# A change to a kernel

A Trainium2 kernel in raw Bass. Each change is traced through the code before it is run; then its result is given, and at the end why.

## The inputs

From the reference program:

~~~python
D_MODEL = 1024
BATCH = 1
SEQ = 256
DEPTH = 2
HEAD_DIM = 64
Q_BLOCK = 128
ROPE_THETA = 10000.0
NORM_EPS = 1e-6
A_HEADS = 8
A_KV_HEADS = 2
IDX_HEADS = 4
IDX_DIM = 64
DSA_TOPK = 256
B_HEADS = 8
B_KV_HEADS = 2
SWA_WINDOW = 128
C_HEADS = 8
C_KV_HEADS = 2
CMP_STRIDE = 16
CMP_LEN = 2 * CMP_STRIDE
CMP_HIDDEN = 128
SLC_BLOCK = 64
SLC_TOPN = 16
NSA_WINDOW = 512
D_HEADS = 8
Q_LORA = 256
KV_LORA = 128
NOPE_DIM = 64
ROPE_DIM = 32
V_DIM = 64
N_EVEN = (DEPTH + 1) // 2
N_ODD = DEPTH // 2
AB_SPLITS = (A_HEADS * HEAD_DIM, A_KV_HEADS * HEAD_DIM, A_KV_HEADS * HEAD_DIM, IDX_HEADS * IDX_DIM, IDX_DIM, IDX_HEADS, A_HEADS * HEAD_DIM, B_HEADS * HEAD_DIM, B_KV_HEADS * HEAD_DIM, B_KV_HEADS * HEAD_DIM, B_HEADS * HEAD_DIM)
AB_COLS = sum(AB_SPLITS)
AB_WIDTH = (A_HEADS + B_HEADS) * HEAD_DIM
CD_SPLITS = (C_HEADS * HEAD_DIM,) + (C_KV_HEADS * HEAD_DIM,) * 6 + (C_HEADS * 3, C_HEADS * HEAD_DIM, Q_LORA, KV_LORA, ROPE_DIM, D_HEADS * V_DIM)
DEPTH_2 = 1
N_MOD = 6
def setup_inputs(seed=0):
    out = dict(first_inputs(seed))
    for name, value in second_inputs(seed + 1).items():
        if name != "x":
            out[name + "_2"] = value
    return out
def setup_inputs(seed=0):
    import zlib
    import numpy as np
    out = dict(_drawn_inputs(seed))
    spreads = {}
    factors = {'a_qk_norm': 8.0,
     'a_kidx_norm': 3.982,
     'b_qk_norm': 8.0,
     'b_sinks': 64.0,
     'cd_norm': 4.69,
     'c_q_norm': 8.0,
     'c_k_norm': 8.0,
     'c_cmp_pe': 4.367,
     'd_q_lat_norm': 8.0,
     'd_kv_lat_norm': 7.853,
     'd_nope_norm': 8.0,
     'd_rope_norm': 8.0,
     'norm1_g_2': 40.739,
     'lambda_q1_2': 8.0,
     'lambda_k1_2': 8.0,
     'lambda_q2_2': 3.318,
     'lambda_k2_2': 8.0,
     'subln_g_2': 200.0,
     'pool_scale_2': 4.389,
     'norm2_g_2': 24.718,
     'b_router_group_2': 44.443,
     'b_router_expert_2': 48.363,
     'final_g_2': 25.505}
    for name, (base, spread) in spreads.items():
        noise = np.random.default_rng([zlib.crc32(name.encode()), seed]).standard_normal(out[name].shape)
        drawn = base * np.exp(spread * noise) if base else spread * noise
        out[name] = jnp.asarray(drawn.astype(out[name].dtype))
    for name, factor in factors.items():
        out[name] = (out[name] * factor).astype(out[name].dtype)
    return out
~~~

## The kernel

This version passes the check below. Parts that the changes do not touch are left out, as marked.

~~~python
import math
from contextlib import ExitStack
import numpy as np
import concourse.bass as bass
from concourse import mybir
P = 128
D = 1024
SEQ = 256
NT = SEQ // P
KD = D // P
HD = 64
NEG = -1.0e30
# ... lines 13 to 16 left out
NE = 32
FC = 4
CAP = 32
QUADS = NE // 4
SLOTS = 6
SLOT = 4096
# ... lines 23 to 42 left out
CONST_SIZES = [("ident", P), ("cos64", NT * 64), ("sin64", NT * 64), ("cos32", NT * 32), ("sin32", NT * 32),
# ... lines 44 to 57 left out
UNITS = ([("B", g, t) for t in range(NT) for g in range(2)] + [("A", g, t) for t in range(NT) for g in range(2)],
         [("S", g, t) for t in range(NT) for g in range(2)] + [("W", g, t) for t in range(NT) for g in range(2)],
         [("D", g, t) for t in range(NT) for g in range(2)],
         [("E", g, t) for t in range(NT) for g in range(2)])
ALL_UNITS = [u for part in UNITS for u in part]
U0 = [0, 8, 16, 20, 24]
def build(nc, x, ab_w, ab_out_w, cd_w, cmp_w1, cmp_w2, uq_w, ukv_w, cd_out_w, ada_w, ada_b, in_w, pool_mt, pool_w,
# ... lines 65 to 68 left out
    with ctx:
# ... lines 70 to 86 left out
        def upto(name, n):
            return sem(name), before_stage.get(name, 0) + n
        def sem(name):
            name = stage_of.get(name, name)
            if name not in made:
                made[name] = ctx.enter_context(nc.semaphore("s_" + name))
            return made[name]
        ring = [sb(f"ring{i}", [P, SLOT]) for i in range(SLOTS)]
        X = sb("X", [P, NT, D])
        hT = sb("hT", [P, KD, SEQ])
        Y = sb("Y", [P, NT, AB_N])
        MOD = sb("MOD", [P, 6, D])
# ... lines 99 to 106 left out
        st = sb("st", [P, 64])
        st2 = sb("st2", [P, 64])
        rs = sb("rs", [P, 64])
# ... lines 110 to 128 left out
        WT = sb("WT", [P, NT, NE])
        banks = ctx.enter_context(nc.psum_tensor("banks", [P, 8, 512], F32))
        bank = [banks[:, i, :] for i in range(8)]
        MK = sb("MK", [P, NT, NE])
        PM = sb("PM", [P, NT, NE])
        crowd = sb("crowd", [P, 1], mybir.dt.int32)
        zerob = sb("zerob", [P, 512], BF16)
        extra = sb("extra", [P, D])
# ... lines 137 to 142 left out
        ident = const("ident")
        scrA = PB[:, :, :].rearrange("p a n -> p (a n)")
        scrB = PTB[:, :, :, :].rearrange("p a b n -> p (a b n)")
        mod_flat = MOD[:, :, :].rearrange("p a n -> p (a n)")
# ... lines 147 to 149 left out
        yacc = [Y[:, t, D:2 * D] for t in range(NT)]
        hid, sig = [QT[:, 4 * i:4 * i + 4, :] for i in range(2)]
        def ada_part(c):
            return QT[:, 13:15, :] if c < 7 else hT[:, 6:8, :]
        qt_flat = QT[:, :, :].rearrange("p a n -> p (a n)")
        def part(a, n, k=1):
# ... lines 156 to 161 stand in the diff
        ones = qt_flat[:, 2688:2816]
        YE = qt_flat[:, 2816:3840]
        def spare(a):
            return Y[:, 0, 2048 + a:2304 + a].rearrange("p (t n) -> p t n", t=NT)
        SEL, SW, SWT = spare(0), spare(256), spare(512)
        chunks = []
# ... lines 168 to 183 left out
        add_cols("about", ab_out_w, D)
# ... lines 185 to 193 left out
        add_cols("cdout", cd_out_w, D)
        chunks.append(("rows", [(0, D, 1, norm_rows[:, 0:1]), (D, D, 1, norm_rows[:, 2:3])], ("final_row", 1)))
        add_cols("win", in_w, 2048)
        add_ada(10, 11)
        chunks.append(("pool", [(0, 2048, 8, pool_mt), (2048, 512, 4, pool_w), (2560, D, 1, norm_rows[:, 1:2])],
                       ("G_rows", 2)))
        add_ada(11, 12)
        add_cols("wout", out_w, D)
# ... lines 202 to 209 left out
        def weights(name):
            return ring[index[name] % SLOTS]
# ... lines 212 to 217 left out
        def eslot(j):
            return (E0 + j) % SLOTS
# ... lines 220 to 230 left out
        def expert_weight(e, s, j):
# ... lines 232 to 234 left out
            if isinstance(e, int) and e == 2 and j == 1:
                return lambda k: MOD[:, 1 + k // 2, 512 * (k % 2):512 * (k % 2) + 512]
            n = SLOT // (KD if j < 2 else FC)
            return lambda k: ring[eslot(3 * s + j)][:, n * k:n * k + n]
        def expert_landed(eng, e, s, i, j):
# ... lines 240 to 244 left out
            slot = eslot(3 * s + j)
            eng.wait_ge(*upto(f"slot{slot}", i * 16 + (loads_of[slot] + 16 - skipped)))
        def gathered_weight(e, j):
            if (e, j) == (2, 2):
                return lambda c: (X[:, 0, :], X[:, 1, :], SMB[:, KD:KD + D], extra[:, :])[c]
            if (e, j) == (3, 0):
                return lambda k: hT[:, 2 * k:2 * k + 2, :].rearrange("p a n -> p (a n)") if k < 4 else \
                    Y[:, (k - 4) // 2, D + 512 * (k % 2):D + 512 * (k % 2) + 512]
            return expert_weight(e, e % 2, j)
        def gathered_landed(eng, e, j):
            ahead = {(2, 0): ("ahead0", 32), (2, 1): ("ahead1", 16), (2, 2): ("ahead2", 48), (3, 0): ("ahead3", 32)}
            if (e, j) in ahead:
                eng.wait_ge(*upto(*ahead[e, j]))
                return
            slot = eslot(3 * (e % 2) + j)
            skipped = 1 if e >= 4 and (e % 2 == 0 or j == 0) else 0
            eng.wait_ge(*upto(f"slot{slot}", loads_of[slot] + 16 * (e // 2 + 1 - skipped)))
# ... lines 262 to 267 left out
        def _(sp):
            def load_x(t):
                sp.dma_start(X[:, t, :], x[t * P:(t + 1) * P, :]).then_inc(sem(f"ld_x{t}"), 16)
            load_x(0)
            sp.dma_start(C[:, 0:P], consts[:, 0:P]).then_inc(sem("ld_id"), 16)
            sp.dma_start(SMB[:, 0:KD], smalls[:, 0:KD]).then_inc(sem("ld_col"), 16)
            load_x(1)
            for i, (name, parts, _) in enumerate(chunks):
                if name == "abin1":
                    sp.dma_start(C[:, P:CO_N], consts[:, P:CO_N]).then_inc(sem("ld_c"), 16)
                    sp.dma_start(SMB[:, KD:SM_N], smalls[:, KD:SM_N]).then_inc(sem("ld_s"), 16)
                if i >= SLOTS:
                    s, n = chunks[i - SLOTS][2]
                    sp.wait_ge(*upto(s, n))
                for off, n, k, src in parts:
                    dst = ring[i % SLOTS][:, off:off + n].rearrange("p (k n) -> p k n", k=k)
                    sp.dma_start(dst, src).then_inc(sem(f"slot{i % SLOTS}"), 16)
                if name == "abin5":
                    sp.dma_start(mod_flat[:, 0:3584], ada_b[:, 0:3584]).then_inc(sem("ld_b"), 16)
                    sp.dma_start(RW[:, :, :], router_w.rearrange("(p k) n -> p k n", k=KD)).then_inc(sem("ld_r"), 16)
                if name == "cdout1":
                    sp.wait_ge(*upto("dq_T", 8))
                    sp.dma_start(mod_flat[:, 3584:5120], ada_b[:, 3584:5120]).then_inc(sem("ld_b"), 16)
                if name == "win0":
                    sp.wait_ge(*upto("pv", U0[3]))
                    sp.dma_start(mod_flat[:, 5120:6144], ada_b[:, 5120:6144]).then_inc(sem("ld_b"), 16)
            srcs = [lambda e: gate_w[bass.ds(e, 1), :, :].rearrange("e (p k) f -> p (e k) f", k=KD),
                    lambda e: up_w[bass.ds(e, 1), :, :].rearrange("e (p k) f -> p (e k) f", k=KD),
                    lambda e: down_w[bass.ds(e, 1), :, :].rearrange("e (p c) n -> p (e c) n", c=FC)]
            def load_expert(j, e):
                k = KD if j % 3 < 2 else FC
                sp.dma_start(ring[eslot(j)][:, :].rearrange("p (k n) -> p k n", k=k), srcs[j % 3](e))\
                  .then_inc(sem(f"slot{eslot(j)}"), 16)
            for j in range(6):
                if j == 4:
                    sp.wait_ge(*upto("pT", U0[4]))
                    sp.wait_ge(*upto("pv", U0[4]))
                    gate2 = gate_w[2:3, :, :].rearrange("e (p k) f -> p (e k) f", k=KD)
                    for half, dst in enumerate((scrA, scrB)):
                        sp.dma_start(dst.rearrange("p (k n) -> p k n", k=4), gate2[:, 4 * half:4 * half + 4, :])\
                          .then_inc(sem("ahead0"), 16)
                s, n = chunks[NFRONT - SLOTS + j][2]
                sp.wait_ge(*upto(s, n))
                load_expert(j, j // 3)
            sp.wait_ge(*upto("moe_xn", NT))
            sp.dma_start(mod_flat[:, D:5 * D].rearrange("p (k n) -> p k n", k=KD), srcs[1](2)).then_inc(sem("ahead1"), 16)
            def load_pairs(slot_free):
# ... lines 315 to 320 left out
                with sp.Fori(2, NE // 2 - 1) as i:
# ... lines 322 to 327 left out
                for j in (2, 3, 4, 5):
                    slot_free(j, NE - 4 + j // 3)
                    load_expert(j, NE - 2 + j // 3)
            def load_gathered(j, e, freed_by):
                sp.wait_ge(*upto("g_down" if j % 3 == 2 else "g_gu", freed_by + 1))
                load_expert(j, e)
            def dense_free(j, e):
                if j % 3 < 2:
                    sp.wait_ge(*upto("gu_mm", e * FC + FC))
                else:
                    sp.wait_ge(*upto("down_mm", e + 1))
            sp.wait_ge(*upto("flag", 1))
            crowded = sp.value_load(crowd[0:1, 0:1], min_val=0, max_val=1)
            with sp.If(crowded == 0):
                gate3, down2 = srcs[0](3), srcs[2](2)
                sp.wait_ge(*upto("x_in", 2))
                sp.dma_start(X[:, :, :], down2[:, 0:2, :]).then_inc(sem("ahead2"), 16)
                sp.dma_start(SMB[:, KD:KD + D].unsqueeze(1), down2[:, 2:3, :]).then_inc(sem("ahead2"), 16)
                sp.dma_start(extra[:, :].unsqueeze(1), down2[:, 3:4, :]).then_inc(sem("ahead2"), 16)
                sp.dma_start(hT_flat.rearrange("p (k n) -> p k n", k=4), gate3[:, 0:4, :]).then_inc(sem("ahead3"), 16)
                sp.dma_start(Y[:, :, D:2 * D].rearrange("p t (k n) -> p t k n", k=2),
                             gate3[:, 4:8, :].rearrange("p (t k) n -> p t k n", t=2)).then_inc(sem("ahead3"), 16)
                for j in range(3):
                    load_gathered(j, 4, 0)
                load_gathered(4, 3, 1)
# ... lines 353 to 367 stand in the diff
                 ("fin0", 0, 1), ("fin1", 1, 1)]
        ROOT = {r[0]: i + 1 for i, r in enumerate(ROOTS)}
        @block.gpsimd
        def _(pool):
            pool.memset(mhalf[:, :], -0.5).then_inc(sem("half"), 1)
            pool.wait_ge(*upto("half", 1))
            for n, (name, a, k) in enumerate(ROOTS):
                r = N_CMP if name == "kc" else P
                pool.wait_ge(*upto("ms", n + 1))
                pool.tensor_tensor(rs[0:r, a:a + k], st2[0:r, a:a + k], mhalf[0:r, a:a + k], ALU.pow)\
# ... lines 378 to 389 left out
        def _(act):
            def sumsq(src, dst, name, scratch):
                act.activation(scratch, src, ACT.Square, accum_out=dst).then_inc(sem(name), 1)
            def turned_rows(tag, t, col=None):
                act.wait_ge(*upto(tag + "_T", 2 * t + 1))
                ts = slice(t * P, (t + 1) * P)
                if col is None:
                    act.activation(hT[:, 0:4, ts], bank[4 + 2 * t][:, :].rearrange("p (k n) -> p k n", k=4), ACT.Copy)\
# ... lines 398 to 400 left out
                for k in range(4):
                    ins = act.activation(hT[:, k, ts], bank[4 + 2 * t][:, k * P:(k + 1) * P], ACT.Copy,
                                         scale=SMB[:, a + k:a + k + 1])
                ins.then_inc(sem(tag + "_Ta"), 1)
            def evac_cols(tag, total, own=None):
                for c in range(-(-total // 512)):
                    n = min(512, total - 512 * c)
                    act.wait_ge(*upto(tag + "_mm", 2 * c + 1))
                    act.activation(Y[:, 0, 512 * c:512 * c + n], bank[(2 * c) % 4][:, 0:n], ACT.Copy)\
                       .then_inc(sem(tag + "_Pa"), 1)
                    if own is not None and c >= own:
                        act.wait_ge(*upto(tag + "_Pv", c))
                        act.wait_ge(*upto(tag + "_mm", 2 * c + 2))
                        act.activation(Y[:, 1, 512 * c:512 * c + n], bank[(2 * c + 1) % 4][:, 0:n], ACT.Copy)\
                           .then_inc(sem(tag + "_Pv"), 1)
                    yield c
            def squares_of_x(name, t):
                sumsq(X[:, t, :], st[:, t:t + 1], name + "_ss", Y[:, t, D:2 * D])
            exps = [0]
            def exp_unit(u):
# ... lines 421 to 425 left out
                scale = 96 ** -0.5 if kind == "D" else 0.125
# ... lines 427 to 432 left out
            def evac_PT(u):
# ... lines 434 to 437 left out
                act.activation(PTB[:, u % 2, 0:nb, :], banks[:, 4:4 + nb, :], ACT.Copy).then_inc(sem("ptA"), 1)
            def attention(part, ada=lambda u: None, after=lambda u: None, early=lambda: None):
                lo, hi = U0[part], U0[part + 1]
# ... lines 441 to 443 left out
                for u in range(lo, hi):
                    evac_PT(u)
                    c = ada(u)
                    if c is not None:
                        act.wait_ge(*upto("ada_mm", c + 1))
                        act.activation(ada_part(c), bank[7][:, :], ACT.Copy).then_inc(sem("ada_p"), 1)
# ... lines 450 to 469 left out
            for j in range(0, 7, 2):
                act.wait_ge(*upto("abq_T", j + 1))
                n = 2 if j < 6 else 1
                act.activation(QT[:, 2 * j:2 * j + n, :], bank[4 + j % 4][:, 0:256 * n], ACT.Copy)\
# ... lines 474 to 487 left out
            def take_cd(c, t, b, how=ACT.Copy):
                act.wait_ge(*upto("cdin_mm", 2 * c + t + 1))
                act.activation(cd_columns(c, t), bank[b][:, 0:CD_WIDTHS[c]], how).then_inc(sem("cdin_Pv" if t else "cdin_Pa"), 1)
            def sum_squares(t, i, src, squares):
                act.activation(squares, src, ACT.Square, accum_out=st[:, 8 * t + i:8 * t + i + 1])
# ... lines 493 to 505 left out
            act.activation(tmp[:, 0:128], bank[5][:, 0:128], ACT.Copy).then_inc(sem("cmp_c"), 1)
# ... lines 507 to 517 left out
            for half in range(2):
                act.wait_ge(*upto("ukv_mm", half + 1))
                b3 = bank[2 + half][:, :].rearrange("p (h d) -> p h d", h=4)
                act.activation(Dk[:, 0, :].rearrange("p (h d) -> p h d", h=8)[:, 4 * half:4 * half + 4, 0:64],
                               b3[:, :, 0:64], ACT.Copy).then_inc(sem("d_a"), 1)
                act.activation(Dv[:, 0, 256 * half:256 * half + 256].rearrange("p (h d) -> p h d", h=4),
                               b3[:, :, 64:128], ACT.Copy).then_inc(sem("d_a"), 1)
# ... lines 525 to 527 left out
            act.activation(Dq[0][:, 0:512], bank[7][:, :], ACT.Copy).then_inc(sem("d_a"), 1)
            act.wait_ge(*upto("uq_mm", 2))
            for t in range(NT):
                act.activation(Dq[t][:, 512:768], bank[2][:, 256 * t:256 * t + 256], ACT.Copy).then_inc(sem("d_a"), 1)
# ... lines 532 to 543 left out
            act.activation(QT[:, 4:6, :], bank[4][:, :], ACT.Copy).then_inc(sem("cdc_Ta"), 1)
            act.wait_ge(*upto("cdc_T", 3))
            act.activation(QT[:, 2:4, :], bank[7][:, :], ACT.Copy).then_inc(sem("cdc_Ta"), 1)
# ... lines 547 to 556 left out
            def turned_compressed():
                for t in range(NT):
                    act.wait_ge(*upto("c_T", t + 1))
                    act.activation(scrB[:, P * t:P * t + P], bank[4 + t][:, 0:P], ACT.Copy).then_inc(sem("c_Ta"), 1)
# ... lines 561 to 568 left out
            for j in range(0, 8, 2):
                act.wait_ge(*upto("dq_T", j + 1))
                act.activation(QT[0:96, 2 * j:2 * j + 2, :], bank[4 + j % 4][0:96, :], ACT.Copy)\
# ... lines 572 to 583 left out
            for j in range(0, 4, 2):
                act.wait_ge(*upto("eq_T", j + 1))
                act.activation(QT[:, 2 * j:2 * j + 2, :], bank[4 + j % 4][:, :], ACT.Copy).then_inc(sem("eq_Ta"), 1)
# ... lines 587 to 600 left out
                act.activation(rt[:, t, 1, 0:4], rt[:, t, 1, 0:4], ACT.Exp, accum_out=rt[:, t, 4, 0:1]).then_inc(sem("r_ge"), 1)
            act.wait_ge(*upto("r_e", 1))
            act.activation(rt[:, :, 2, 0:8], rt[:, :, 2, 0:8], ACT.Exp).then_inc(sem("r_ee"), 1)
            def silu_gates(e, first=False):
                for c in range(FC):
                    act.wait_ge(*upto("gu_mm", e * FC + (c + 1)))
                    if c == 0 and not first:
# ... lines 608 to 614 stand in the diff
                               bank[0][:, :].rearrange("p (k n) -> p k n", k=4), ACT.Copy).then_inc(sem("g_xc"), 1)
            def gathered_silu(e):
                act.wait_ge(*upto("g_gu", e + 1))
                if e > 0:
                    act.wait_ge(*upto("g_hid", e))
                act.activation(SIG, bank[1][0:64, 0:256], ACT.Silu).then_inc(sem("g_sig"), 1)
            def take_hidden(e):
                act.wait_ge(*upto("g_ht", e + 1))
# ... lines 623 to 630 stand in the diff
                for e in range(NE):
                    gathered_silu(e)
                    if e % 4 in (1, 2) and e // 4 + 1 < QUADS:
                        take_tokens(e // 4 + 1, e % 4 - 1)
                    take_hidden(e)
                for b in range(4):
                    act.wait_ge(*upto("sums", b + 1))
                    sumsq(bank[4 + b][:, :], st[:, b:b + 1], "sum_ss", Y[:, b // 2, D + 512 * (b % 2):D + 512 * (b % 2) + 512])
            with act.Else():
                silu_gates(0, True)
                with act.Fori(1, NE) as e:
# ... lines 642 to 646 left out
        def _(v):
            count = {}
            def go(ins, name):
                ins.then_inc(sem(name), 1)
                count[name] = count.get(name, 0) + 1
# ... lines 652 to 655 left out
            def means(k, scale, rws=P, a=0, eps=EPS):
                go(v.tensor_scalar(st2[0:rws, a:a + k], st[0:rws, a:a + k], scale, eps, ALU.mult, ALU.add), "ms")
# ... lines 658 to 677 left out
            def scale_x(name, t, rows_=None):
                v.wait_ge(*upto(name + "_ss", t + 1))
                means(1, 1.0 / D, a=t)
                rooted()
                if rows_ is None:
                    go(v.tensor_scalar(Y[:, t, 0:D], X[:, t, :], rs[:, t:t + 1], None, ALU.mult), name + "_xn")
                else:
                    go(v.scalar_tensor_tensor(out=Y[:, t, 0:D], in0=Y[:, t, 0:D], scalar=rs[:, t:t + 1],
                                              in1=MOD[:, rows_[1], :], op0=ALU.mult, op1=ALU.add), name + "_xn")
            def add_x(tag, j, gate=None, scale=None):
                c, t = j // 2, j % 2
                cols = slice(512 * c, 512 * c + 512)
                v.wait_ge(*upto(tag + "_mm", j + 1))
                src = bank[j % 4][:, :]
                if gate is not None:
                    link(v.tensor_tensor(tmp[:, :], src, MOD[:, gate, cols], ALU.mult))
                    src = tmp[:, :]
                link(v.tensor_tensor(X[:, t, cols], X[:, t, cols], src, ALU.add), tag + "_x")
                if scale is not None:
                    link(v.tensor_tensor(Y[:, t, cols], X[:, t, cols], MOD[:, scale, cols], ALU.mult))
# ... lines 698 to 724 left out
            def gain_heads(z, name, runs):
                at = 0
                for i, n in enumerate(runs):
                    part, g = heads(z[:, 64 * at:64 * (at + n)], n), small(name)[:, 64 * i:64 * i + 64]
                    go(v.tensor_tensor(part, part, bc_heads(g, n), ALU.mult), "dve")
                    at += n
                v.wait_ge(*upto("dve", count["dve"]))
            def max_unit(u):
# ... lines 733 to 736 left out
                scale = 96 ** -0.5 if kind == "D" else 0.125
                b = 2 * (u % 2)
                link(v.tensor_reduce(mx[:, o].rearrange("p (g r) -> p g r", g=2),
                                     banks[:, b:b + 2, 0:2 * K].rearrange("p g (r k) -> p g r k", r=2), AX.X, ALU.max))
# ... lines 741 to 749 left out
            def post(u):
# ... lines 751 to 772 left out
                if kind == "D":
# ... lines 774 to 788 left out
            def attention(part, between=None, after=lambda u: None, early=lambda: None):
                lo, hi = U0[part], U0[part + 1]
# ... lines 791 to 800 left out
            def ada(c):
                v.wait_ge(*upto("ada_s", c + 1))
                v.wait_ge(*upto("ld_b", 16 if c < 7 else 32 if c < 10 else 48))
                cols = mod_flat[:, 512 * c:512 * c + 512]
                link(v.tensor_tensor(cols, cols, bank[7][:, :], ALU.add), "ada_v")
            def ada_rows(u):
                c = ada_during(u)
                if c is not None:
                    ada(c)
                    if c == 10:
                        arrived(v, "pool")
                        link(v.scalar_tensor_tensor(out=MOD[:, 4, :], in0=MOD[:, 4, :], scalar=1.0,
                                                    in1=weights("pool")[:, 2560:2560 + D], op0=ALU.add, op1=ALU.mult),
                             "G_rows")
            def latent_sums(t):
                v.wait_ge(*upto("d_sq", 2 * t + 2))
                sq = Dsq[:, t, 0:768].rearrange("p (h d) -> p h d", h=8)
                s0 = st[:, 24 * t:24 * t + 24]
                go(v.tensor_reduce(s0[:, 0:8], sq[:, :, 0:64], AX.X, ALU.add), "dve")
                link(v.tensor_reduce(s0[:, 8:16], sq[:, :, 64:96], AX.X, ALU.add))
                go(v.tensor_reduce(s0[:, 16:24], heads(Dsq[:, t, 768:1280], 8), AX.X, ALU.add), "dve")
                link(v.tensor_scalar(s0[:, 8:16], s0[:, 8:16], 2.0, None, ALU.mult))
                means(24, 1.0 / HD, a=24 * t)
            def latent_norm(t):
                q3, k3 = heads(Dq[t], 8), heads(Dk[:, t, :], 8)
                r0 = rs[:, 24 * t:24 * t + 24]
# ... lines 827 to 838 left out
            def heads_normed(t):
                v.wait_ge(*upto("esub_sq", t + 1))
                o = slice(4 * t, 4 * t + 4)
                link(v.tensor_reduce(st[:, o], heads(Y[:, t, 2048:2560], 4, 128), AX.X, ALU.add))
                means(4, 1.0 / 128, a=4 * t)
                rooted()
                link(v.tensor_scalar(rs[:, o], rs[:, o], 1.0 - LAMBDA_INIT, None, ALU.mult))
                z = heads(Y[:, t, 0:512], 4, 128)
                link(v.tensor_tensor(z, z, bc_dim(rs[:, o], 4, 128), ALU.mult))
# ... lines 848 to 859 left out
            go(v.tensor_copy(identb[:, :], ident), "masks")
            go(v.tensor_copy(bandcaus[:, P:2 * P], const("causal")), "masks")
            go(v.tensor_copy(bandcaus[:, 0:P], const("band")), "masks")
            go(v.tensor_reduce(own_head[:, :], ident.rearrange("p (h n) -> p h n", n=16), AX.X, ALU.add), "own_head")
# ... lines 864 to 868 left out
            for t in range(NT):
                v.wait_ge(*upto("ab_sq", t + 1))
                link(v.tensor_reduce(st[:, 21 * t:21 * t + 21], heads(scratch[t][0][:, 0:1344], 21), AX.X, ALU.add))
                means(21, 1.0 / HD, a=21 * t)
            for t in range(NT):
# ... lines 874 to 876 left out
                link(v.tensor_tensor(z, z, bc_dim(rs[:, 21 * t:21 * t + 21], 21), ALU.mult))
# ... lines 878 to 925 left out
            cmp_x = [scrB[:, 1024 * half:1024 * half + 512].rearrange("p (g n l) -> p g n l", g=2, l=16)
                     for half in range(2)]
            go(v.memset(cmp_x[1][:, :, 15, :], 0.0), "cmp_in")
            v.wait_ge(*upto("cda_T", 1))
            for half in range(2):
                for g in range(2):
                    n = 16 - half
                    go(v.tensor_tensor(cmp_x[half][:, g, 0:n, :], cin[:, g, half:16, :],
                                       pe[:, 16 * half:16 * half + 16].unsqueeze(1).to_broadcast([P, n, 16]), ALU.add),
                       "cmp_in")
            for t in range(NT):
                v.wait_ge(*upto("cd_sq", t + 1))
                s0, m0 = st[:, 8 * t:8 * t + 8], st2[:, 8 * t:8 * t + 8]
                link(v.tensor_reduce(s0[:, 3:7], heads(scrA[:, 256 * t:256 * t + 256], 4), AX.X, ALU.add))
# ... lines 940 to 942 left out
            for t in range(NT):
# ... lines 944 to 946 left out
                go(v.tensor_scalar(cq, cq, rs[:, 8 * t:8 * t + 1], None, ALU.mult), "dve")
                go(v.tensor_scalar(ck, ck, rs[:, 8 * t + 1:8 * t + 2], None, ALU.mult), "cd_lat")
            def rope_keys(t):
                r0, z = rs[:, 8 * t:8 * t + 8], Y[:, t, CD["ks"]:CD["ks"] + 256]
                link(v.tensor_tensor(heads(z, 4), heads(z, 4), bc_dim(r0[:, 3:7], 4), ALU.mult))
                for i in range(2):
                    half, g = heads(z[:, 128 * i:128 * i + 128], 2), small("gain_cd")[:, 64 * i + 64:64 * i + 128]
                    go(v.tensor_tensor(half, half, bc_heads(g, 2), ALU.mult), "dve")
# ... lines 955 to 972 left out
            def query_sums(t):
                v.wait_ge(*upto("qc_sq", t + 1))
                a = 16 + 8 * t
                link(v.tensor_reduce(st[:, a:a + 8], heads(scrA[:, 1024 + 512 * t:1536 + 512 * t], 8), AX.X, ALU.add))
                means(8, 1.0 / HD, a=a)
            def rope_queries(t):
# ... lines 979 to 981 left out
                link(v.tensor_tensor(z, z, bc_dim(rs[:, 16 + 8 * t:24 + 8 * t], 8), ALU.mult))
# ... lines 983 to 992 left out
            link(v.tensor_reduce(st[0:N_CMP, 32:34], heads(kcv[0:N_CMP, 2, :], 2), AX.X, ALU.add))
# ... lines 994 to 997 left out
            link(v.tensor_tensor(kc3, kc3, bc_dim(rs[0:N_CMP, 32:34], 2, 64, N_CMP), ALU.mult))
# ... lines 999 to 1002 left out
            for half in range(2):
                v.wait_ge(*upto("ukv_mm", half + 3))
                b3 = bank[4 + half][:, :].rearrange("p (h d) -> p h d", h=4)
                go(v.tensor_copy(heads(Dk[:, 1, :], 8)[:, 4 * half:4 * half + 4, 0:64], b3[:, :, 0:64]), "d_v")
                go(v.tensor_copy(heads(Dv[:, 1, 256 * half:256 * half + 256], 4), b3[:, :, 64:128]), "d_v")
# ... lines 1008 to 1025 left out
            def compressed_shift(t):
                s0 = st[:, 24 * t:24 * t + 24]
# ... lines 1028 to 1033 left out
                link(v.tensor_reduce(s0[:, 0:8], pc[:, :, 0:N_CMP], AX.X, ALU.max))
# ... lines 1035 to 1037 left out
            def compressed_sums(t):
                s0 = st[:, 24 * t:24 * t + 24]
# ... lines 1040 to 1044 left out
                link(v.tensor_reduce(s0[:, 8:16], pc[:, :, 0:N_CMP], AX.X, ALU.add))
# ... lines 1046 to 1049 left out
            def compressed_outputs():
                for t in range(NT):
                    compressed_sums(t)
                for t in range(NT):
                    v.wait_ge(*upto("c_pv", t + 1))
                    link(v.tensor_tensor(heads(Y[:, t, 0:512], 8), heads(bank[6 + t][:, :], 8),
                                         bc_dim(st[:, 24 * t + 16:24 * t + 24], 8), ALU.mult), "c_done")
# ... lines 1057 to 1077 left out
            link(v.scalar_tensor_tensor(out=MOD[:, 1, :], in0=MOD[:, 1, :], scalar=1.0, in1=weights("rows")[:, 0:D],
                                        op0=ALU.add, op1=ALU.mult), "G_rows")
            add_and_norm("cdout", "e1", "e1x", rows_=(1, 0))
            link(v.tensor_scalar(MOD[:, 0, :], weights("rows")[:, D:2 * D], math.sqrt(D), None, ALU.mult), "final_row")
# ... lines 1082 to 1107 left out
            def first_best(vals, n, hot, sc):
                link(v.tensor_reduce(st[:, 0:2], vals, AX.X, ALU.max))
                link(v.tensor_tensor(sc, vals, each(st[:, 0:2], n), ALU.is_equal))
                link(v.tensor_tensor(sc, sc, rank[:, 0:n].unsqueeze(1).to_broadcast([P, NT, n]), ALU.mult))
                link(v.tensor_reduce(st[:, 2:4], sc, AX.X, ALU.max))
                link(v.tensor_tensor(hot, sc, each(st[:, 2:4], n), ALU.is_equal))
# ... lines 1114 to 1118 left out
            link(v.tensor_tensor(rt[:, :, 1, 0:4], lg[:, :, 0:4], each(st[:, 0:2], 4), ALU.subtract), "r_g")
            el, masked = rt[:, :, 2, 0:8], rt[:, :, 0, 4:36].rearrange("p t (g e) -> p t g e", g=4)
            link(v.tensor_tensor(masked, masked, ghot.unsqueeze(3).to_broadcast([P, NT, 4, 8]), ALU.mult))
            link(v.tensor_reduce(el, masked.rearrange("p t g e -> p t e g"), AX.X, ALU.add))
# ... lines 1123 to 1125 left out
            link(v.tensor_tensor(el, el, each(st[:, 0:2], 8), ALU.subtract), "r_e")
# ... lines 1127 to 1136 left out
            link(v.tensor_reduce(st[:, 4:6], hot2, AX.X, ALU.add))
            link(v.tensor_tensor(st[:, 4:6], st[:, 4:6], rt[:, :, 4, 0], ALU.mult))
            link(v.reciprocal(st[:, 6:8], st[:, 4:6]))
            link(v.tensor_tensor(hot2, hot2, each(st[:, 6:8], 8), ALU.mult))
            link(by_group(WT, hot2))
            iota = const("iota")
            def add_experts(t):
                v.wait_ge(*upto("gated", 2 * t + 2))
                v.tensor_tensor(X[:, t, :], X[:, t, :], yacc[t], ALU.add).then_inc(sem("res"), 1)
            def dense_experts():
# ... lines 1147 to 1149 left out
                with v.Fori(0, NE) as e:
# ... lines 1151 to 1157 left out
                        v.scalar_tensor_tensor(out=a, in0=bank[4 + j][:, :], scalar=WT[:, t, bass.ds(e, 1)], in1=a,
                                               op0=ALU.mult, op1=ALU.add).then_inc(sem("acc"), 1)
                v.wait_ge(*upto("acc", 4 * NE))
            def quad(a, q):
                return a[:, :, 4 * q:4 * q + 4].unsqueeze(3).to_broadcast([P, NT, 4, CAP])
            def by_expert(a):
# ... lines 1164 to 1170 stand in the diff
            def spread(q):
                v.wait_ge(*upto("g_sel", q + 1))
                if q > 0:
                    v.wait_ge(*upto("g_swt", q))
                v.tensor_tensor(by_expert(SW), by_expert(SEL), quad(WT, q), ALU.mult).then_inc(sem("g_sw"), 1)
            def hidden(e):
                v.wait_ge(*upto("g_sig", e + 1))
                if e > 0:
                    v.wait_ge(*upto("g_ht", e))
                v.tensor_tensor(HID, SIG, bank[1][64:128, 0:256], ALU.mult).then_inc(sem("g_hid"), 1)
            def outputs(e):
                s = e % 4
                v.wait_ge(*upto("g_down", e + 1))
                if s == 0 and e > 0:
                    v.wait_ge(*upto("g_add", e // 4))
                for c in range(4):
                    ins = v.tensor_tensor(YE[CAP * s:CAP * s + CAP, 256 * c:256 * c + 256], bank[2][CAP * c:CAP * c + CAP, 0:256],
                                          MOD[CAP * s:CAP * s + CAP, 5, 256 * c:256 * c + 256], ALU.mult)
# ... lines 1189 to 1194 left out
            v.wait_ge(*upto("mk", 1))
            v.wait_ge(*upto("place", 3))
            link(v.scalar_tensor_tensor(out=PM[:, :, :], in0=bank[2][:, 0:2 * NE].rearrange("p (t e) -> p t e", t=NT),
                                        scalar=1.0, in1=MK[:, :, :], op0=ALU.add, op1=ALU.mult))
            link(v.tensor_scalar(PM[:, :, :], PM[:, :, :], -1.0, None, ALU.add))
            select(0)
# ... lines 1201 to 1212 stand in the diff
                            select(q + 1)
                            spread(q + 1)
                    outputs(e)
                for t in range(NT):
# ... lines 1217 to 1229 stand in the diff
                    for c in range(2):
                        cols = slice(512 * c, 512 * c + 512)
                        v.tensor_tensor(yacc[t][:, cols], yacc[t][:, cols], MOD[:, 5, cols], ALU.mult)\
                         .then_inc(sem("gated"), 1)
                    add_experts(t)
                roots[0] -= NT
                for t in range(NT):
                    v.wait_ge(*upto("fin_ss", t + 1))
# ... lines 1238 to 1244 stand in the diff
                for j, pieces in enumerate(srcs):
                    before(j)
                    if j >= 4:
                        pe.wait_ge(*upto(tag + ("_Tv" if j % 2 else "_Ta"), (j - 4) // 2 + 1))
                    at = 0
                    for src in pieces:
# ... lines 1251 to 1253 left out
                        ins = pe.transpose(bank[4 + j % 4][0:n, at:at + P], src, ident)
                        at += P
                    ins.then_inc(sem(tag + "_T"), 1)
            def turn_rows(tag, base, t):
                for half in range(2):
                    for k in range(4):
                        a = base + 4 * half + k
                        ins = pe.transpose(bank[4 + 2 * t + half][:, k * P:(k + 1) * P], Y[:, t, a:base + D:KD], ident)
# ... lines 1262 to 1286 left out
            def score_unit(u):
# ... lines 1288 to 1292 left out
                for h in (0, 2, 1, 3):
                    dst = score_of(u, h)
                    if kind == "D":
# ... lines 1296 to 1317 left out
            def value(kind, g, h, kb):
# ... lines 1319 to 1324 left out
                if kind == "D":
# ... lines 1326 to 1329 left out
            def finish_unit(u, hi, c, fill=lambda u: None):
# ... lines 1331 to 1336 left out
                for kb in range(nb):
                    for h in range(4):
                        ins = pe.transpose(bank[4 + kb][:, h * P:(h + 1) * P],
                                           PB[:, u % 2, h * K + kb * P:h * K + kb * P + P], ident)
# ... lines 1341 to 1359 left out
            def attention(part, ada=lambda u: None, fill=lambda u: None, early=lambda: None):
                lo, hi = U0[part], U0[part + 1]
# ... lines 1362 to 1411 left out
            project("about", D, first_outputs)
# ... lines 1413 to 1424 left out
            def turn_into(b, srcs, name):
                for i, src in enumerate(srcs):
                    ins = pe.transpose(bank[b][:, P * i:P * i + P], src, ident)
# ... lines 1428 to 1439 left out
            cin = [scrB[:, 1024 * half:1024 * half + 512].rearrange("p (n l) -> p n l", l=16) for half in range(2)]
            for l in range(0, 32, 2):
                half = l // 16
                for odd in range(2):
                    for i in range(2):
                        r, o = slice(64 * i, 64 * i + 64), 64 * i + 32 * odd
                        ins = pe.matmul(bank[5][o:o + 32, 0:128], cin[half][r, :, l % 16 + odd],
# ... lines 1447 to 1465 left out
            for t in range(NT):
                for half in range(2):
                    pe.matmul(bank[2 + 2 * t + half][:, :], QT[:, 8, t * P:(t + 1) * P],
                              lat[:, 1536 + 512 * half:2048 + 512 * half], start=True, stop=True)\
                      .then_inc(sem("ukv_mm"), 1)
            uq = lat[:, 0:1536].rearrange("p (k n) -> p k n", k=2)
            def latent_queries(out, t, cols):
                for k in range(2):
                    ins = pe.matmul(out, QT[:, 10 + k, t * P:(t + 1) * P], uq[:, k, cols], start=(k == 0), stop=(k == 1))
# ... lines 1475 to 1483 left out
            pe.transpose(bank[6][:, 256:256 + N_CMP], kcv[0:N_CMP, 0, :], ident[0:N_CMP, 0:N_CMP])\
# ... lines 1485 to 1503 left out
            def compressed():
                pe.wait_ge(*upto("vc_own", 1))
                for t in range(NT):
                    pe.wait_ge(*upto("c_exp", t + 1))
                    pe.transpose(bank[4 + t][:, 0:P], tmp[:, P * t:P * t + P], ident).then_inc(sem("c_T"), 1)
# ... lines 1509 to 1534 left out
            project("cdout", D, second_outputs)
# ... lines 1536 to 1563 left out
            project("wout", D, third_outputs)
            rows_ready = normed_rows("moe", "mx")
            for t in range(NT):
# ... lines 1567 to 1573 left out
                for c in range(2):
                    ins = pe.matmul(bank[4 + 2 * t + c][:, :], ident, X[:, t, 512 * c:512 * c + 512], start=True, stop=False)
# ... lines 1576 to 1601 left out
            pe.matmul(bank[2][:, 0:NE], before, MK[:, 0, :], start=True, stop=True).then_inc(sem("place"), 1)
            pe.matmul(bank[2][:, NE:2 * NE], before, MK[:, 1, :], start=True, stop=False)
            pe.matmul(bank[2][:, NE:2 * NE], ones, MK[:, 0, :], start=False, stop=True).then_inc(sem("place"), 1)
            pe.matmul(bank[2][:, 2 * NE:3 * NE], ones, MK[:, 0, :], start=True, stop=False)
            pe.matmul(bank[2][:, 2 * NE:3 * NE], ones, MK[:, 1, :], start=False, stop=True).then_inc(sem("place"), 1)
            def gather(q, half):
                pe.wait_ge(*upto("g_sel", q + 1))
# ... lines 1609 to 1615 stand in the diff
                                        start=(t == 0), stop=(t == NT - 1))
# ... lines 1617 to 1623 stand in the diff
                def strip(k, j):
                    wk = (wg, wu)[j // 2](k).rearrange("p (f c) -> p f c", c=FC)
                    return pe.matmul(bank[1][CAP * j:CAP * j + CAP, 0:256], XG[q % 2][:, k, CAP * s:CAP * s + CAP],
                                     wk[:, :, 2 * (j % 2):2 * (j % 2) + 2], start=(k == 0), stop=(k == KD - 1))
                gathered_landed(pe, e, 0)
                if e == NE - 1:
                    for k in range(KD):
                        for j in range(2):
                            strip(k, j)
                    gathered_landed(pe, e, 1)
                    for k in range(KD):
                        for j in range(2, 4):
                            ins = strip(k, j)
                else:
                    gathered_landed(pe, e, 1)
                    for k in range(KD):
                        for j in range(4):
                            ins = strip(k, j)
                ins.then_inc(sem("g_gu"), 1)
            def turn_hidden(e):
                pe.wait_ge(*upto("g_hid", e + 1))
                if e > 0:
                    pe.wait_ge(*upto("g_hc", e))
                for j in range(2):
# ... lines 1648 to 1659 stand in the diff
                                        wd(c)[:, 256 * n:256 * n + 256], start=(c == 0), stop=(c == FC - 1))
# ... lines 1661 to 1667 stand in the diff
            def add_outputs(q, last=False):
                pe.wait_ge(*upto("g_swc", q + 1))
                pe.wait_ge(*upto("g_ye", 4 * q + 4))
                for j in range(4):
                    ins = pe.matmul(bank[4 + j][:, :], SWT[:, j // 2, :], YE[:, 512 * (j % 2):512 * (j % 2) + 512],
                                    start=False, stop=last)
                    if last:
# ... lines 1675 to 1688 stand in the diff
                        turn_spread(q)
# ... lines 1690 to 1699 stand in the diff
                expert(1, 1, 0, False)
                expert(2, 0, 1, False)
                expert(3, 1, 1, False)
                with pe.Fori(2, NE // 2) as i:
                    for s in range(2):
                        expert(i * 2 + s, s, i, False)
def shape_constants():
# ... lines 1707 to 1715 left out
    c = {"ident": np.eye(P, dtype=f), "rank": np.broadcast_to(8.0 - np.arange(8), (P, 8))}
# ... lines 1717 to 1746 left out
def kernel(**inputs):
# ... lines 1748 to 1786 left out
    args["out"] = nc.dram_tensor("out_0", (SEQ, D), mybir.dt.float32, kind="ExternalOutput").ap()
    build(nc, **args)
    r = run_bass_kernel_spmd(nc, [feed], core_ids=[0])
    return r.results[0]["out_0"].reshape(1, SEQ, D)
~~~

## The check

Each version is built for the chip and then run in the instruction-level simulator with its race detector on. The run must end, and the outputs must be finite and agree with the reference within bounds. A version can fail by a data race, a semaphore race, a deadlock, NaN or inf, wrong values, a read of memory that it has not written, or a refusal by the build. The simulator fills memory that was never written with NaN and refuses most reads of bytes that still belong to an earlier tile. The race detector takes semaphore waits and drains, with what follows from them, as order. Queue order serves between TensorE's matmuls and transposes, except in the row-tile case below; on another engine it does not order a compute instruction's write after an earlier compute instruction's read, whatever the distance. It also counts as data races, when nothing orders them, two engines on one PSUM bank and 32-partition quadrant, reads included; two matmuls from different row tiles of one tiling mode into one bank and quadrant; and two Pool instructions in which different Q7 cores both read or both write the same 16 partitions, the cores being counted from each operand's start partition. A wait on an engine's compute instruction covers its earlier compute instructions. Most reads of SBUF or PSUM bytes last written under another tensor's name are refused, padding included.

## Change 1, to the kernel above

~~~diff
--- before.py
+++ after.py
@@ -156,6 +156,7 @@
             return qt_flat[:, a:a + n].rearrange("p (k n) -> p k n", k=k)
         scratch = [(scrA, scrB), (qt_flat[:, 0:2048], qt_flat[:, 2048:4096])]
         XG = [part(1024 * i, 1024, KD) for i in range(2)]
+        GX = part(1024, 1024)[:, 0, :]
         SIG = qt_flat[64:128, 2048:2304]
         HID = qt_flat[0:64, 2304:2560]
         HG = qt_flat[:, 2560:2688]
@@ -353,15 +354,26 @@
                 load_gathered(5, 3, 1)
                 for j in (3, 4, 5):
                     load_gathered(j, 5, 1 if j == 3 else 3)
-                for e in range(6, NE):
+                for e in range(6, NE - 2):
                     for j in range(3):
                         load_gathered(3 * (e % 2) + j, e, e - 2)
+                for e in (NE - 2, NE - 1):
+                    for j in range(2):
+                        load_gathered(3 * (e % 2) + j, e, e - 2)
+                load_gathered(2, NE - 2, NE - 4)
+                sp.wait_ge(*upto("g_down", NE - 2))
+                down = srcs[2](NE - 1)
+                for half in range(2):
+                    sp.dma_start(ring[eslot(5)][:, 2048 * half:2048 * half + 2048].rearrange("p (k n) -> p k n", k=2),
+                                 down[:, 2 * half:2 * half + 2, :]).then_inc(sem("last_down"), 16)
             with sp.Else():
                 load_pairs(dense_free)
             for t in range(NT):
-                sp.wait_ge(*upto("out", t + 1))
-                sp.dma_start(out[t * P:(t + 1) * P, :], X[:, t, :]).then_inc(sem("st"), 16)
-            sp.wait_ge(*upto("st", 16 * NT))
+                for c in range(2):
+                    sp.wait_ge(*upto("out", 2 * t + c + 1))
+                    sp.dma_start(out[t * P:(t + 1) * P, 512 * c:512 * c + 512], X[:, t, 512 * c:512 * c + 512])\
+                      .then_inc(sem("st"), 16)
+            sp.wait_ge(*upto("st", 32 * NT))
         ROOTS = [("ab0", 0, 1), ("ab1", 1, 1), ("abh0", 0, 21), ("abh1", 21, 21), ("cd0", 0, 1), ("cd1", 1, 1), ("cdl0", 0, 7), ("cdl1", 8, 7),
                  ("cdq0", 16, 8), ("kc", 32, 2), ("cdq1", 24, 8), ("dh0", 0, 24), ("dh1", 24, 24), ("e10", 0, 1), ("e11", 1, 1),
                  ("esub0", 0, 4), ("esub1", 4, 4), ("moe0", 0, 1), ("moe1", 1, 1),
@@ -608,7 +620,7 @@
                         act.wait_ge(*upto("hid", e * FC))
                     act.activation(sig[:, c, :], bank[c][:, 0:SEQ], ACT.Silu).then_inc(sem("hid_e"), 1)
             def take_tokens(q, half):
-                act.wait_ge(*upto("g_x", 2 * q + half + 1))
+                act.wait_ge(*upto("g_x", 2 * q + half + 3))
                 if q >= 2:
                     act.wait_ge(*upto("g_gu", 4 * q - 4))
                 act.activation(XG[q % 2][:, 4 * half:4 * half + 4, :],
@@ -623,8 +635,11 @@
                 if e > 0:
                     act.wait_ge(*upto("g_down", e))
                 act.activation(HG, bank[3][:, 0:128], ACT.Copy).then_inc(sem("g_hc"), 1)
-            take_tokens(0, 0)
-            take_tokens(0, 1)
+            act.wait_ge(*upto("g_x", 1))
+            act.activation(GX[:, 0:512], bank[0][:, :], ACT.Copy).then_inc(sem("g_rowa"), 1)
+            act.wait_ge(*upto("g_x", 3))
+            act.activation(XG[0][:, 0:4, :], bank[0][:, :].rearrange("p (k n) -> p k n", k=4), ACT.Copy)\
+               .then_inc(sem("g_xc"), 1)
             act.wait_ge(*upto("flag", 1))
             crowded = act.value_load(crowd[0:1, 0:1], min_val=0, max_val=1)
             with act.If(crowded == 0):
@@ -1164,7 +1179,7 @@
                 return a.rearrange("p t (s n) -> p t s n", s=4)
             def select(q):
                 if q > 0:
-                    v.wait_ge(*upto("g_x", 2 * q))
+                    v.wait_ge(*upto("g_x", 2 * q + 2))
                     v.wait_ge(*upto("g_sw", q))
                 v.tensor_tensor(by_expert(SEL), iota.unsqueeze(1).unsqueeze(1).to_broadcast([P, NT, 4, CAP]), quad(PM, q),
                                 ALU.is_equal).then_inc(sem("g_sel"), 1)
@@ -1201,12 +1216,19 @@
             spread(0)
             link(v.tensor_reduce(st[:, 0:1], bank[2][:, 2 * NE:3 * NE], AX.X, ALU.max))
             go(v.tensor_scalar(crowd[:, :], st[:, 0:1], CAP + 0.5, None, ALU.is_gt), "flag")
+            v.wait_ge(*upto("g_x", 2))
+            go(v.tensor_copy(GX[:, 512:1024], bank[1][:, :]), "g_rows")
+            v.wait_ge(*upto("g_x", 4))
+            go(v.tensor_copy(XG[0][:, 4:8, :], bank[3][:, :].rearrange("p (k n) -> p k n", k=4)), "g_xv")
             v.wait_ge(*upto("flag", 1))
             crowded = v.value_load(crowd[0:1, 0:1], min_val=0, max_val=1)
             with v.If(crowded == 0):
                 for e in range(NE):
                     q = e // 4
-                    hidden(e)
+                    if e < NE - 1:
+                        hidden(e)
+                    if e == NE - 2:
+                        hidden(NE - 1)
                     if e % 4 == 0:
                         turned(q)
                         if q + 1 < QUADS:
@@ -1217,13 +1239,11 @@
                     o = slice(2 * t, 2 * t + 1)
                     v.wait_ge(*upto("sum_ss", 2 * t + 2))
                     go(v.tensor_scalar(st2[:, t:t + 1], st[:, o], st[:, 2 * t + 1:2 * t + 2], D * EPS, ALU.add, ALU.add), "ms")
-                for t in range(NT):
                     rooted()
                     for c in range(2):
                         cols = slice(512 * c, 512 * c + 512)
-                        ins = v.scalar_tensor_tensor(out=X[:, t, cols], in0=bank[4 + 2 * t + c][:, :], scalar=rs[:, t:t + 1],
-                                                     in1=MOD[:, 0, cols], op0=ALU.mult, op1=ALU.mult)
-                    ins.then_inc(sem("out"), 1)
+                        v.scalar_tensor_tensor(out=X[:, t, cols], in0=bank[4 + 2 * t + c][:, :], scalar=rs[:, t:t + 1],
+                                               in1=MOD[:, 0, cols], op0=ALU.mult, op1=ALU.mult).then_inc(sem("out"), 1)
             with v.Else():
                 dense_experts()
                 for t in range(NT):
@@ -1238,7 +1258,7 @@
                     means(1, 1.0, a=t, eps=D * EPS)
                     rooted()
                     v.scalar_tensor_tensor(out=X[:, t, :], in0=X[:, t, :], scalar=rs[:, t:t + 1], in1=MOD[:, 0, :],
-                                           op0=ALU.mult, op1=ALU.mult).then_inc(sem("out"), 1)
+                                           op0=ALU.mult, op1=ALU.mult).then_inc(sem("out"), 2)
         @block.tensor
         def _(pe):
             def transposes(tag, srcs, before=lambda j: None):
@@ -1609,7 +1629,7 @@
                 if q > 0 and half == 0:
                     pe.wait_ge(*upto("g_swc", q))
                 if half == 1:
-                    pe.wait_ge(*upto("g_xc", 2 * q + 1))
+                    pe.wait_ge(*upto("g_xc", 2 * q))
                 for k in range(4):
                     for t in range(NT):
                         ins = pe.matmul(bank[0][:, P * k:P * k + P], Y[:, t, 4 * half + k:D:KD], SEL[:, t, :],
@@ -1617,7 +1637,9 @@
                 ins.then_inc(sem("g_x"), 1)
             def gate_up(e):
                 q, s = e // 4, e % 4
-                pe.wait_ge(*upto("g_xc", 2 * q + 2))
+                pe.wait_ge(*upto("g_xc", 2 * q + 1))
+                if q == 0:
+                    pe.wait_ge(*upto("g_xv", 1))
                 if e > 0:
                     pe.wait_ge(*upto("g_hid", e))
                 wg, wu = gathered_weight(e, 0), gathered_weight(e, 1)
@@ -1648,12 +1670,15 @@
                     ins = pe.transpose(bank[3][:, 64 * j:64 * j + 64], HID[:, j:256:2], ident[0:64, 0:64])
                 ins.then_inc(sem("g_ht"), 1)
             def down(e):
-                gathered_landed(pe, e, 2)
+                if e < NE - 1:
+                    gathered_landed(pe, e, 2)
                 pe.wait_ge(*upto("g_hc", e + 1))
                 if e > 0:
                     pe.wait_ge(*upto("g_ye", e))
                 wd = gathered_weight(e, 2)
                 for c in range(FC):
+                    if e == NE - 1 and c % 2 == 0:
+                        pe.wait_ge(*upto("last_down", 8 * c + 16))
                     a = 64 * (c % 2) + CAP * (c // 2)
                     for n in range(4):
                         ins = pe.matmul(bank[2][CAP * n:CAP * n + CAP, 0:256], HG[:, a:a + CAP],
@@ -1661,7 +1686,7 @@
                 ins.then_inc(sem("g_down"), 1)
             def turn_spread(q):
                 pe.wait_ge(*upto("g_sw", q + 1))
-                pe.wait_ge(*upto("g_xc", 2 * q + 2))
+                pe.wait_ge(*upto("g_xc", 2 * q + 1))
                 for t in range(NT):
                     ins = pe.transpose(bank[0][:, P * t:P * t + P], SW[:, t, :], ident)
                 ins.then_inc(sem("g_swt"), 1)
@@ -1675,14 +1700,27 @@
                         ins.then_inc(sem("sums"), 1)
                 if not last:
                     ins.then_inc(sem("g_add"), 1)
-            for half in range(2):
-                gather(0, half)
+            def gather_rows():
+                pe.wait_ge(*upto("g_sel", 1))
+                for half in range(2):
+                    for t in range(NT):
+                        ins = pe.matmul(bank[half][:, :], SEL[:, t, :], Y[:, t, 512 * half:512 * half + 512],
+                                        start=(t == 0), stop=(t == NT - 1))
+                    ins.then_inc(sem("g_x"), 1)
+                pe.wait_ge(*upto("g_rowa", 1))
+                pe.wait_ge(*upto("g_rows", 1))
+                for half in range(2):
+                    for k in range(4):
+                        ins = pe.transpose(bank[3 * half][:, P * k:P * k + P], GX[:, 4 * half + k:D:KD], ident)
+                    ins.then_inc(sem("g_x"), 1)
+            gather_rows()
             pe.wait_ge(*upto("flag", 1))
             crowded = pe.value_load(crowd[0:1, 0:1], min_val=0, max_val=1)
             with pe.If(crowded == 0):
                 for e in range(NE):
                     q = e // 4
-                    gate_up(e)
+                    if e < NE - 1:
+                        gate_up(e)
                     if e % 4 == 0:
                         if q > 0:
                             add_outputs(q - 1)
@@ -1690,10 +1728,13 @@
                     elif e % 4 < 3 and q + 1 < QUADS:
                         gather(q + 1, e % 4 - 1)
                     turn_hidden(e)
+                    if e == NE - 2:
+                        gate_up(NE - 1)
                     down(e)
                 add_outputs(QUADS - 1, last=True)
             with pe.Else():
-                pe.wait_ge(*upto("g_xc", 2))
+                pe.wait_ge(*upto("g_xc", 1))
+                pe.wait_ge(*upto("g_xv", 1))
                 for b in range(4, 8):
                     pe.matmul(bank[b][:, :], identb[:, :], zerob[:, :], start=False, stop=True)
                 expert(0, 0, 0, True)
~~~

### Trace

1. The hunks in order.
- `GX`: new view of `qt_flat[:, 1024:2048]`, the bytes of `XG[1]`.
- sp: experts 30 and 31 load their gate and up parts first. Then slot `eslot(2)` is loaded, then expert 31's down matrix goes into `eslot(5)` as two DMAs on the new semaphore `last_down`. Output stores become four half rows on `st`.
- act: `take_tokens` waits `g_x` at `2q+half+3`. The first tokens become a copy of bank 0 to `GX[:, 0:512]` (`g_rowa`) and a copy of bank 0 to `XG[0][:, 0:4]` (`g_xc`).
- vector: `select` waits `2q+2`; bank 1 goes to `GX[:, 512:1024]` (`g_rows`), bank 3 to `XG[0][:, 4:8]` (`g_xv`); `hidden(31)` moves ahead; `out` counts halves, by 2 in the dense path.
- pe: waits of `gather`, `gate_up` and `turn_spread` shift; `down(31)` waits on `last_down`; `gather_rows` is new; `gate_up(31)` moves before `down(30)`.

2. Shapes of `gather_rows`. `part(1024, 1024)[:, 0, :]` is [128, 1024]. The matmul gives `SEL[:, t, :].T @ Y[:, t, 512*half:...]`, 128 slots by 512 fp32 columns: one bank. The transpose reads `GX[:, 4*half+k:D:KD]`, 128 columns at step 8, and puts column 8p+4half+k on partition p. The old matmul on `Y[:, t, 4*half+k:D:KD]` gave that same layout, so the values agree.

3. Does the new `g_x` count fit? `gather_rows` posts 1, 2 (matmuls) and 3, 4 (transposes). `gather(1,0)` posts 5 and `gather(1,1)` posts 6. `take_tokens(1,0)` waits 2+0+3 = 5, `take_tokens(7,1)` waits 18, the last one posted. `select(1)` waits 4 and `select(2)` waits 6, both after the reads of `SEL`. The mapping behind `stage_of` and `before_stage` is left out, so any base that depends on a total stays unseen.

4. `g_xc`: the first copy posts 1, `take_tokens(1,0)` 2, `take_tokens(1,1)` 3. `gather(1,1)` waits 2, so bank 0's first half is already read. `gate_up(4)` waits 3 and `turn_spread(1)` waits 3. For q = 0 the waits are 1 plus `g_xv` 1. These agree.

5. Could two engines meet on a bank in `gather_rows`? Act reads bank 0 after `g_x` 1 while PE writes bank 1. Vector reads bank 1 after `g_x` 2. PE's transposes into banks 0 and 3 follow `pe.wait_ge(*upto("g_rowa", 1))` and the same on `g_rows`. Act reads bank 0 after 3 while PE writes bank 3; vector reads bank 3 after 4. `gate_up(0)` writes bank 1 only after `g_xv` 1, which covers the earlier `g_rows` copy too; `turn_hidden(0)` writes bank 3 later still. The earlier users of banks 1 and 3 are mostly in left-out lines.

6. GX against `XG[1]`: act writes `XG[1]` in `take_tokens(1,0)` after `g_x` 5, a PE increment behind all the transposes. In the dense branch `sig` is these same bytes; act writes it after `gu_mm`, also behind them on PE. `hid` covers `XG[0]`, whose vector write PE waits for with `pe.wait_ge(*upto("g_xv", 1))` before `expert(0, ...)`. The overlaps are ordered.

7. Does moving `gate_up(31)` deadlock? PE at e = 30: `gate_up(30)`, `turn_hidden(30)`, `gate_up(31)`, `down(30)`. `gate_up(31)` needs `g_hid` 31, which is `hidden(30)`, already awaited by `turn_hidden(30)`. Its slots 3 and 4 are reloaded after `g_gu` 30, posted by `gate_up(29)`. Act runs silu(30), `take_hidden(30)` (`g_ht` 31, `g_down` 30), silu(31) (`g_gu` 32, `g_hid` 31). Vector runs `hidden(30)`, `hidden(31)` (`g_sig` 32, `g_ht` 31), `outputs(30)` (`g_down` 31). `down(30)` needs `g_hc` 31 and `g_ye` 30, from `outputs(29)`. No cycle appears.

8. Slot reuse at the end: `load_gathered(2, NE-2, NE-4)` waits `g_down` 29, which is `down(28)`, the last reader. The split load waits `g_down` 30, which is `down(29)`, the last reader of `eslot(5)`. Half 0 fills ring columns 0 to 2047, weights c = 0 and 1; half 1 fills c = 2 and 3. The bytes are right.

9. `last_down` itself. The writes are `for half in range(2): sp.dma_start(...).then_inc(sem("last_down"), 16)`, with no wait between the two. The reader waits `pe.wait_ge(*upto("last_down", 8 * c + 16))`: 16 at c = 0, 32 at c = 2. Does 16 mean that half 0 has landed? Both DMAs are in flight on one semaphore, and each adds 16. The Trainium skill's page on DMA bandwidth and descriptors says completion on one issuing engine is not FIFO, and that with two DMAs in flight sharing a semaphore an intermediate threshold can be filled by the later DMA's increments. So the wait for 16 can be met by half 1's increments, or a mix of both, before half 0 is in `ring[eslot(5)]`.

10. Could some line close it? A wait between the DMAs, two names, or one wait for the total would; none is there. The printed `ahead0`, `ahead1`, `ahead2` and `ahead3` loads are read at totals 32, 16, 48 and 32, and `load_x` gives each tile its own `ld_x{t}`. `st` is awaited at 32*NT = 64, the total of four stores. Only the wait for 16 on `last_down` is partial. The suspicion stands, and on the matmuls of c = 0 it also leaves the read of half 0 unordered.

11. Remaining places. At the end, `ms` for t = 0 is followed by `rooted()` and then t = 1, in the order fin0, fin1; columns `t` differ, so pool and vector touch different bytes. Each `out` half posts 1, giving 1 to 4, and sp waits `2*t+c+1`. The dense branch posts 2 per row, so both halves' waits are met together after the full row is written. The skill's overview lists compute increments as by 1; whether the builder refuses 2 is not shown.

12. Weighing. Buffers, banks and reordered expert steps hold on the printed lines. The partial wait on `last_down` is present on every schedule of the gathered path: two unordered DMA increments can each satisfy it. The forecast is a semaphore race there, with the unordered weight read as its consequence. Lesser risks are the unseen stage table and the increment of 2.

Verdict before the run: it fails with a semaphore race (chance of passing: 9 in 100).

### Result

The version failed with a semaphore race.

~~~text
SemaphoreRace: PE (I-6470) waits for semaphore $132 s_last_down >= 16, which can be met by SP (I-347) (incremented it to 16) and also by SP (I-348) (incremented it to 32): on hardware the wait may pass after either.
~~~

## Trying a fix

Step 9 of the trace found this fault. SP I-347 and I-348 are the half 0 and half 1 loads, both counted on s_last_down. PE I-6470 is the wait for 16 at c = 0, which either increment can meet. Each half needs a semaphore of its own.

~~~diff
--- before.py
+++ after.py
@@ -366,5 +366,5 @@
                 for half in range(2):
                     sp.dma_start(ring[eslot(5)][:, 2048 * half:2048 * half + 2048].rearrange("p (k n) -> p k n", k=2),
-                                 down[:, 2 * half:2 * half + 2, :]).then_inc(sem("last_down"), 16)
+                                 down[:, 2 * half:2 * half + 2, :]).then_inc(sem(f"last_down{half}"), 16)
             with sp.Else():
                 load_pairs(dense_free)
@@ -1679,5 +1679,5 @@
                 for c in range(FC):
                     if e == NE - 1 and c % 2 == 0:
-                        pe.wait_ge(*upto("last_down", 8 * c + 16))
+                        pe.wait_ge(*upto(f"last_down{c // 2}", 16))
                     a = 64 * (c % 2) + CAP * (c // 2)
                     for n in range(4):
~~~

At c = 0 PE waits for 16 on last_down0 and at c = 2 for 16 on last_down1. Each name has one load, so 16 is its total and only that half can meet it; the split is kept. One more semaphore is needed. A fault hidden by the first message, such as one in the unseen stage table or earlier bank users, is the remaining risk, judged small. Chance of passing: 88 in 100.

The patched version passed the check.

The run confirms that the two new names remove the race, and no further fault shows; the patched version was not run on a chip. The patch cures the fault and keeps the split, so c = 0 and c = 1 need only half 0. "Each half needs a semaphore of its own" is too strong: step 10 names a wait between the DMAs or one wait for the total as other ways.

## Why change 1 failed

The rule that decides the case is the message's, and the Trainium skill's DMA page states the same: two DMAs in flight on one semaphore can pass a wait for the first DMA's share before its data has landed. The kernel before the change loaded the matrix with one DMA and waited for its full count.

On the chip the result could be wrong. The page reports stale reads on trn2 in this pattern, and one issuing engine does not complete its DMAs in FIFO order. Here the matmuls at c = 0 could read what the ring slot held before, expert 29's down matrix (not run on a chip).

The trace in hindsight. The trace's forecast was right, by the right cause; step 9 decided it.

Step 10 is false in "Only the wait for 16 on `last_down` is partial". `ada` waits `16 if c < 7 else 32 if c < 10 else 48` on `ld_b`, whose three printed loads total 48. Those loads are spaced by the waits on `dq_T` and `pv`; what links them to `ada`'s waits is in left-out lines.

Steps 3 and 5 left the stage table and the earlier bank users open, and step 11 the increment of 2. The patched version keeps all of these, so the check accepts them. The reordered expert 31 of step 7 passes as well.

To carry over. When one DMA is split so that its reader can start on the first part, check that each part has its own semaphore, or that the later part's increment is ordered after the first part's or after the reader's wait for the first part. With two DMAs in flight on one semaphore and no such order, a wait below their total does not show which bytes have landed.
